# A change to a kernel

A Trainium2 kernel in Tile. Each change is traced through the code before it is run; then its result is given, and at the end why.

## The inputs

From the reference program:

~~~python
D_MODEL = 1024
BATCH = 1
SEQ = 512
DEPTH = 2
MEM_LEN = 256
EPS = 1e-6
NEG_INF = -1e30
FORCE_SCORE = 1e4
CONV_CH = 512
CONV_WIDTH = 31
NSA_HEADS = 8
NSA_KV_GROUPS = 2
NSA_HEAD_DIM = 64
CMP_BLOCK = 32
CMP_STRIDE = 16
CMP_HIDDEN = 256
SLC_BLOCK = 64
N_SELECT = 16
WINDOW = 512
NSA_QBLOCK = 64
MLA_HEADS = 4
Q_RANK = 384
KV_RANK = 256
QK_NOPE = 128
QK_ROPE = 64
V_DIM = 128
ROPE_THETA = 10000.0
ATTN_QBLOCK = 128
REL_BUCKETS = 32
REL_MAX_DIST = 128
XATTN_HEADS = 4
XATTN_HEAD_DIM = 128
FFN_HIDDEN = -(-8 * D_MODEL // (3 * 256)) * 256
IN_SIZES = (2 * CONV_CH, NSA_HEADS * NSA_HEAD_DIM, 6 * NSA_KV_GROUPS * NSA_HEAD_DIM, 3 * NSA_HEADS, Q_RANK, KV_RANK, QK_ROPE, 3 * D_MODEL)
IN_COLS = 2 * CONV_CH + NSA_HEADS * NSA_HEAD_DIM + 6 * NSA_KV_GROUPS * NSA_HEAD_DIM + 3 * NSA_HEADS + Q_RANK + KV_RANK + QK_ROPE + 3 * D_MODEL
kernel_name = 'hybrid_conformer_nsa_mla_block'
~~~

The reference program's inputs, by name, type and shape:

~~~text
x: float32 [1, 512, 1024]
mem: float32 [1, 256, 1024]
positions: int32 [1, 512]
rel_bias: float32 [32, 8]
norm_mix: float32 [2, 1024]
norm_xattn: float32 [2, 1024]
norm_mem: float32 [2, 1024]
norm_ffn: float32 [2, 1024]
norm_final: float32 [1024]
w_in: float32 [2, 1024, 6104]
conv_w: float32 [2, 31, 512]
conv_b: float32 [2, 512]
conv_ln_g: float32 [2, 512]
conv_ln_b: float32 [2, 512]
w_branch_conv: float32 [2, 512, 1024]
cmp_pos_k: float32 [2, 32, 64]
cmp_w1_k: float32 [2, 2048, 256]
cmp_b1_k: float32 [2, 256]
cmp_w2_k: float32 [2, 256, 64]
cmp_pos_v: float32 [2, 32, 64]
cmp_w1_v: float32 [2, 2048, 256]
cmp_b1_v: float32 [2, 256]
cmp_w2_v: float32 [2, 256, 64]
w_branch_nsa: float32 [2, 512, 1024]
mla_norm_q: float32 [2, 384]
mla_norm_kv: float32 [2, 256]
w_uq: float32 [2, 384, 768]
w_ukv: float32 [2, 256, 1024]
w_branch_mla: float32 [2, 512, 1024]
w_out: float32 [2, 1024, 1024]
w_xq: float32 [2, 1024, 512]
w_xkv: float32 [2, 1024, 1024]
w_xo: float32 [2, 512, 1024]
w_gate_up: float32 [2, 1024, 5632]
w_down: float32 [2, 2816, 1024]
~~~

## The kernel

This version passes the check below. Parts that the changes do not touch are left out, as marked.

~~~python
import math
from contextlib import ExitStack, nullcontext
from functools import partial
from itertools import chain, cycle, islice, product as pairs
import concourse.bass as bass
import concourse.tile as tile
from concourse import mybir
from concourse._compat import with_exitstack
F32 = mybir.dt.float32
F32R = mybir.dt.float32r
I32 = mybir.dt.int32
AF = mybir.ActivationFunctionType
OP = mybir.AluOpType
PSUM = bass.MemoryType.PSUM
DRAM = bass.MemoryType.DRAM
L = 2
T = 512
D = 1024
NT = T // 128
KD = D // 128
MEM = 256
EPS = 1e-6
NEG = -1e30
CH = 512
TAPS = 31
HEADS = 8
NCMP = 31
FFN = 2816
NBIAS = 640
Z_A, Z_B, Z_Q = 0, 512, 1024
Z_KC, Z_VC, Z_KS, Z_VS, Z_KW, Z_VW = 1536, 1664, 1792, 1920, 2048, 2176
Z_G, Z_CQ, Z_CKV, Z_KR = 2304, 2328, 2712, 2968
Z_M = 3032
def pieces(value, bits, n):
    out = []
    for _ in range(n - 1):
        e = math.frexp(value)[1]
        step = 2.0 ** (e - bits)
        part = math.floor(value / step) * step
        out.append(part)
        value -= part
    return out + [value]
@with_exitstack
def kernel_body(ctx, tc, x, mem, positions, rel_bias, norm_mix, norm_xattn, norm_mem, norm_ffn, norm_final,
# ... lines 45 to 50 left out
    low = ctx.enter_context(tc.tile_pool(name="low", bufs=1))
    cst = ctx.enter_context(tc.tile_pool(name="cst", bufs=1))
    sb = ctx.enter_context(tc.tile_pool(name="sb", bufs=1))
    odd = ctx.enter_context(tc.tile_pool(name="odd", bufs=1))
    ps = ctx.enter_context(tc.tile_pool(name="ps", bufs=1, space=PSUM))
    dr = ctx.enter_context(tc.tile_pool(name="dr", bufs=1, space=DRAM))
    BUFS = {"op": 36, "P": 6, "PTh": 2, "PTl": 2, "raw": 2, "wh": 3, "wl": 3, "o8": 1, "u": 2, "ca": 4, "BT": 2,
            "st": 16, "st2": 8, "gB": 1, "vec": 1, "kc": 1, "vc": 1, "g24": 1, "rst": 1, "vT": 1, "gm": 2}
    PBUFS = {"mm": 3, "pv": 1, "s": 2, "t": 2}
    ODD = {"u", "st2", "vT", "g24", "rst"}
    def new(tag, shape=(128, 512), dt=F32, name=None):
        return (odd if tag in ODD else sb).tile(list(shape), dt, name=name or tag, tag=tag, bufs=BUFS[tag])
    def bank(tag, name=None):
        return ps.tile([128, 512], F32, name=name or f"ps_{tag}", tag=tag, bufs=PBUFS[tag])
    def f(ap):
        return ap.bitcast(F32)
    end = object()
    def mm3(o, lh, ll, rh, rl, start, stop):
        nc.tensor.matmul(o, lh, rh, start=start, stop=False)
        nc.tensor.matmul(o, lh, rl, start=False, stop=False)
        tick(nc.tensor.matmul(o, ll, rh, start=False, stop=stop))
    def hilo(hi, lo, src, scale=None):
        if scale is None:
            nc.scalar.copy(hi, src)
            nc.vector.tensor_tensor(lo, src, f(hi), op=OP.subtract)
        else:
            nc.scalar.activation(hi, src, AF.Copy, scale=scale)
            nc.vector.scalar_tensor_tensor(lo, src, scale, f(hi), op0=OP.mult, op1=OP.subtract)
    def load(parts):
        raw = new("raw", (128, 2048))
        for view, src in parts(raw):
            nc.sync.dma_start(view, src)
        return raw
    def unit(src, shape):
        n = math.prod(shape)
        h = new("wh", (128, 1024), F32R)
        l = new("wl", (128, 1024), F32R)
        names = " ".join("abc"[:len(shape)])
        kw = dict(zip("abc", shape))
        hv = h[:, :n].rearrange(f"p ({names}) -> p {names}", **kw) if len(shape) > 1 else h[:, :n]
        lv = l[:, :n].rearrange(f"p ({names}) -> p {names}", **kw) if len(shape) > 1 else l[:, :n]
        hilo(hv, lv, src)
        return hv, lv
    def fm_blocks(w, cols, kt):
        per = 2048 // (kt * 128)
        for i in range(0, len(cols), per):
            c = cols[i:i + per]
            n = len(c)
            def parts(raw):
                rv = raw[:, :kt * n * 128].rearrange("p (k c) -> p k c", k=kt)
                j = 0
                while j < n:
                    e = j + 1
                    while e < n and c[e] == c[e - 1] + 128:
                        e += 1
                    yield (rv[:, :, j * 128:e * 128],
                           w[:, c[j]:c[j] + (e - j) * 128].rearrange("(k p) c -> p k c", p=128))
                    j = e
            raw = load(parts)
            rv = raw[:, :kt * n * 128].rearrange("p (k c) -> p k c", k=kt)
            for j in range(n):
                yield unit(rv[:, :, j * 128:(j + 1) * 128], (kt, 128))
    def fm_steps(o, wu, xs, kt, cols=((0, 512),)):
        wh, wl = wu
        for c0, c1 in cols:
            for k in range(kt):
                yield
                xh, xl = xs(k)
                mm3(o[:, c0:c1], wh[:, k, :], wl[:, k, :], xh[:, c0:c1], xl[:, c0:c1], k == 0, k == kt - 1)
    def run(steps):
        for _ in steps:
            pass
    def fm_gemm(*args):
        run(fm_steps(*args))
    mhalf = low.tile([128, 8], F32, name="mhalf")
    nc.vector.memset(mhalf, -0.5)
    warm = low.tile([128, 8], F32, name="warm")
    seen = low.tile([128, 1], F32, name="seen")
# ... lines 129 to 131 left out
    pos_i = low.tile([128, NT], I32, name="pos_i")
    pos_f = low.tile([128, NT], F32, name="pos_f")
    freq = low.tile([128, 56], F32, name="freq")
    ident = cst.tile([128, 128], F32, name="ident")
    ones = cst.tile([128, 128], F32, name="ones")
# ... lines 137 to 140 left out
    xd = dr.tile([T, D], F32, name="xd")
    vd = dr.tile([HEADS, NBIAS], F32, name="vd")
    md = dr.tile([4, 128, 2 * MEM], F32, name="md")
    hTh = cst.tile([128, KD, T], F32R, name="hTh")
    hTl = cst.tile([128, KD, T], F32R, name="hTl")
    def hx(k):
        return hTh[:, k, :], hTl[:, k, :]
    def rows_bcast(src, n):
        return bass.AP(tensor=src.tensor, offset=src.offset, ap=[[0, 128], [1, n]])
    def load_gain(vec):
        g = new("gB", (128, D))
        nc.scalar.dma_start(g, rows_bcast(vec, D))
        return g
    def rstd_of(ss, n):
        r = new("st", (128, 8), name="rs")
        if n == 2:
            nc.vector.scalar_tensor_tensor(r[:, 0:1], ss[:, 0:1], EPS, ss[:, 1:2], op0=OP.add, op1=OP.add)
        else:
            nc.vector.tensor_scalar(r[:, 0:1], ss[:, 0:1], EPS, None, op0=OP.add)
        latest["power"] = nc.gpsimd.tensor_tensor(r[:, 1:2], r[:, 0:1], mhalf[:, 0:1], op=OP.pow)
        return r[:, 1:2]
    def rstd_refined(ss):
        r = new("st", (128, 8), name="rs")
        v, s, a, t, w = (r[:, i:i + 1] for i in range(5))
        nc.vector.scalar_tensor_tensor(v, ss[:, 0:1], EPS, ss[:, 1:2], op0=OP.add, op1=OP.add)
        nc.scalar.activation(s, v, AF.Sqrt)
        nc.vector.reciprocal(a, s)
        nc.vector.scalar_tensor_tensor(t, a, v, a, op0=OP.mult, op1=OP.mult)
        nc.vector.scalar_tensor_tensor(w, t, -3.0, a, op0=OP.add, op1=OP.mult)
        return w
    def square(ss, halves, hn, i):
        hn[i] = new("P", name="hn")
        nc.scalar.activation(hn[i], halves[i], AF.Square, scale=1.0 / 32.0, accum_out=ss[:, i:i + 1])
    def second_squared(halves):
        ss, hn = new("st", (128, 8), name="ss"), {}
        square(ss, halves, hn, 1)
        return ss, hn
# ... lines 178 to 190 left out
    def turn(src, n):
        tp = bank("t")
        for c in range(n):
            nc.tensor.transpose(tp[:, c * 128:(c + 1) * 128], src[:, c * 128:(c + 1) * 128], ident)
        return tp
    def norm_to_hT(halves, g, t, keep=None):
        for turned in norm_then_turn(halves, g, t, keep):
            turned(None)
    def norm_then_turn(halves, g, t, keep=None, begun=None):
        def turned(i, h, product):
            with tc.issue_after(product.ins) if product else nullcontext():
                tp = turn(h, 4).rearrange("p (k c) -> p k c", k=4)
            if keep is not None:
                for dst, k in keep[i]:
                    nc.scalar.copy(dst[:, :, t * 128:(t + 1) * 128], tp[:, k:k + dst.shape[1], :])
            hilo(hTh[:, 4 * i:4 * i + 4, t * 128:(t + 1) * 128], hTl[:, 4 * i:4 * i + 4, t * 128:(t + 1) * 128], tp)
        return [partial(turned, i, h) for i, h in enumerate(norm_rows(halves, g, begun))]
    def turn_next(turns):
        for turned in turns.pop(0) if turns else ():
            turned(latest["product"])
    def first_tokens(x, g, raws):
        keep = tc.keep_in_program_order
        factors, hn, banks, ws = {}, {}, {}, {}
        def factor(t):
            ss = new("st", (128, 8), name="ss")
            hn[t] = [new("P", name="hn") for _ in range(2)]
            for c in range(2):
                keep(nc.scalar.activation(hn[t][c], x(t)[c], AF.Square, scale=1.0 / 32.0, accum_out=ss[:, c:c + 1]))
            r = new("st", (128, 8), name="rs")
            keep(nc.vector.scalar_tensor_tensor(r[:, 0:1], ss[:, 0:1], EPS, ss[:, 1:2], op0=OP.add, op1=OP.add))
            nc.gpsimd.tensor_tensor(r[:, 1:2], r[:, 0:1], mhalf[:, 0:1], op=OP.pow)
            factors[t] = r[:, 1:2]
        def normed(t, c):
            keep(nc.vector.scalar_tensor_tensor(hn[t][c], x(t)[c], factors[t], g[:, c * 512:(c + 1) * 512],
                                                op0=OP.mult, op1=OP.mult))
        def kept_split(hi, lo, src):
            keep(nc.scalar.copy(hi, src))
            keep(nc.vector.tensor_tensor(lo, src, f(hi), op=OP.subtract))
        def turned(t, c):
            k, s = slice(4 * c, 4 * c + 4), slice(t * 128, (t + 1) * 128)
            kept_split(hTh[:, k, s], hTl[:, k, s], turn(hn[t][c], 4).rearrange("p (k c) -> p k c", k=4))
        def weights(i):
            h, lo = (new(w, (128, 1024), F32R)[:, 0:688].rearrange("p (k c) -> p k c", k=2) for w in ("wh", "wl"))
            kept_split(h, lo, raws[i // 2][:, i % 2 * 2:i % 2 * 2 + 2, :])
            return [(2 * i + j, h[:, j, :], lo[:, j, :]) for j in range(2)]
# ... lines 236 to 258 left out
    def show(name, ap, view=None):
        if dbg is not None and name in dbg:
            dst = dbg[name] if view is None else view(dbg[name])
            nc.sync.dma_start(dst, ap)
    cosT = cst.tile([128, NT, 32], F32, name="cosT")
    sinT = cst.tile([128, NT, 32], F32, name="sinT")
    nsinT = cst.tile([128, NT, 32], F32, name="nsinT")
# ... lines 266 to 290 left out
    def bias_rows():
        rb = new("st", (128, 8), name="rb")[0:33]
        nc.vector.memset(rb, NEG)
        nc.sync.dma_start(rb[0:32], rel_bias)
        for c0, c1 in ((0, 512), (512, NBIAS)):
            oh = new("ca", name="oh")
            nc.sync.dma_start(oh[0:33, 0:c1 - c0], c_onehot[:, c0:c1])
            v = bank("s")
            nc.tensor.matmul(v[0:HEADS, 0:c1 - c0], rb, oh[0:33, 0:c1 - c0], start=True, stop=True)
            s = new("ca", name="vs")
            nc.vector.tensor_copy(s[0:HEADS, 0:c1 - c0], v[0:HEADS, 0:c1 - c0])
            nc.scalar.dma_start(vd[:, c0:c1], s[0:HEADS, 0:c1 - c0])
    def back(ap, first, step, n):
        return bass.AP(tensor=ap.tensor, offset=ap.offset + first, ap=[list(x) for x in ap.ap[:-1]] + [[-step, n]])
    def tm_gemm(accs, units, ks, kt, ahead, turns):
        held = []
        def run(group, t):
            for k, wh, wl in group:
                xh, xl = ks(k)
                xh, xl = xh[:, t * 128:(t + 1) * 128], xl[:, t * 128:(t + 1) * 128]
                o = accs[t][:, 0:wh.shape[-1]]
                nc.tensor.matmul(o, xh, wh, start=k == 0, stop=False)
                nc.tensor.matmul(o, xh, wl, start=False, stop=False)
                latest["product"] = nc.tensor.matmul(o, xl, wh, start=False, stop=k == kt - 1)
# ... lines 315 to 326 left out
    def stack_q(dst, src, odd, scale):
        a, b = (slice(64, 128), slice(0, 64)) if odd else (slice(0, 64), slice(64, 128))
        nc.scalar.activation(dst[a], src[a], AF.Copy, scale=scale)
        nc.vector.scalar_tensor_tensor(dst[b], src[a], scale, f(dst[a]), op0=OP.mult, op1=OP.subtract)
    def stack_k(da, db, src, second):
        r = slice(64, 128) if second else slice(0, 64)
        o = slice(0, 64) if second else slice(64, 128)
        nc.scalar.copy(da[r], src[r])
        nc.scalar.copy(da[o], src[r])
        nc.vector.tensor_tensor(db[r], src[r], f(da[r]), op=OP.subtract)
        nc.scalar.copy(db[o], db[r])
    def summed(l):
        W, V, O = w_gate_up[l], w_down[l], w_out[l]
        n, rows = FFN - 256, 64
        up = {i: dr.tile([512, n], F32, name=f"up{l}_{i}") for i in (0, 2)}
        down = {i: dr.tile([128, FFN // 256, 512], F32, name=f"down{l}_{i}") for i in range(4)}
        mixed = {i: dr.tile([128, D // 256, 512], F32, name=f"mixed{l}_{i}") for i in range(4)}
        def added(s, w):
            for dst, src in ((0, w[1][0]), (2, w[0][0]), (1, w[0][0]), (3, w[0][1])):
                if dst in s:
                    yield s[dst], src, None
            for dst, src in ((0, w[1][1]), (2, w[1][0]), (1, s[0]), (3, s.get(1))):
                if dst in s:
                    yield s[dst], src, OP.add
        def rows_of(V, sums):
            for j in range(V.shape[0] // 256):
                yield from added({i: t[:, j, :] for i, t in sums.items()},
                                 [[V[(2 * j + e) * 128:(2 * j + e + 1) * 128, o:o + 512] for e in range(2)]
                                  for o in (0, 512)])
        def steps():
            for r, c in pairs(range(0, 512, rows), (0, n // 2)):
                yield from added({i: t[r:r + rows, c:c + n // 2] for i, t in up.items()},
                                 [[W[q + r:q + r + rows, o + 256 + c:o + 256 + c + n // 2] for q in (0, 512)]
                                  for o in (0, FFN)])
            yield from rows_of(O, mixed)
            yield from rows_of(V, down)
        return up, down, mixed, steps()
    def combine(group):
        (b11, b12), (b21, b22) = (h[0:2] for h in group)
        tc.cur_priority += 100000
        nc.vector.tensor_tensor(b11, b11, b12, op=OP.subtract)
        nc.vector.tensor_tensor(b21, b22, b21, op=OP.subtract)
        nc.vector.tensor_tensor(b21, b21, b11, op=OP.add)
        nc.vector.tensor_tensor(b12, b22, b12, op=OP.subtract)
        tc.cur_priority -= 100000
    latest = {}
    paced = {"due": 0.0, "rate": 0.0, "issued": 0, "steps": iter(())}
    def tick(product):
        latest["product"] = product
        paced["due"] += paced["rate"]
        if paced["due"] >= 1.0:
            paced["due"] -= 1.0
            for dst, src, op in islice(paced["steps"], 1):
                paced["issued"] += 1
                d = nc.gpsimd.dma_start(dst, src, accum_op=op) if op else nc.gpsimd.dma_start(dst, src)
                tc.add_manual_dep(d.ins, product.ins.name, mybir.DependencyInfo(
                    mybir.DependencyClass.Sync, mybir.DependencyReason.DATA), reason="paced")
    def mix(l, x_src, g_mix, x_now, more_x, spill_x, turns, memory):
        W = w_in[l]
        def tm_load(k0, n=4, between=lambda: None):
            def parts(raw):
                rv = raw[:, :4 * 344].rearrange("p (k c) -> p k c", k=4)
                for k in range(0, 4, n):
                    for j, c0, c1 in ((0, Z_VS, Z_KW), (128, Z_VW, Z_CQ), (280, Z_KR, Z_M)):
                        yield (rv[:, k:k + n, j:j + c1 - c0],
                               W[(k0 + k) * 128:(k0 + k + n) * 128, c0:c1].rearrange("(k p) c -> p k c", p=128))
                    if k == 0:
                        between()
            return load(parts)[:, :4 * 344].rearrange("p (k c) -> p k c", k=4)
# ... lines 396 to 420 left out
        def x_units():
            n = KD // len(tm_raw)
            for i, rv in enumerate(tm_raw):
                for k in range(0, n, 2):
                    if l == 0 and i * n + k < 6:
                        continue
                    h, lo = unit(rv[:, k:k + 2, :], (2, 344))
                    yield [(i * n + k + j, h[:, j, :], lo[:, j, :]) for j in range(2)]
# ... lines 429 to 446 left out
        V = [new("op", (128, 4, 128), F32R, name="V") for t in range(NT)]
        def rope(dst, src, n, t):
            s4 = src.rearrange("p h (q d) -> p h q d", q=2)
            d4 = dst.rearrange("p h (q d) -> p h q d", q=2)
            tmp = new("P", name="rt")
            nc.vector.tensor_tensor(tmp[:, 0:n * 64].rearrange("p (h d) -> p h d", d=32),
                                    src.rearrange("p h (q d) -> p (h q) d", q=2),
                                    cosT[:, t, None, :].to_broadcast([128, 2 * n, 32]), op=OP.mult)
            nc.vector.tensor_tensor(d4[:, :, 0, :], s4[:, :, 1, :],
                                    nsinT[:, t, None, :].to_broadcast([128, n, 32]), op=OP.mult)
            nc.vector.tensor_tensor(d4[:, :, 1, :], s4[:, :, 0, :],
                                    sinT[:, t, None, :].to_broadcast([128, n, 32]), op=OP.mult)
            nc.vector.tensor_tensor(dst, dst, tmp[:, 0:n * 64].rearrange("p (h d) -> p h d", h=n), op=OP.add)
# ... lines 460 to 500 left out
        for i, wu in enumerate(fm_blocks(W, [Z_CQ, Z_CQ + 128, Z_CQ + 256, Z_CKV, Z_CKV + 128], KD)):
# ... lines 502 to 512 left out
        X = {}
# ... lines 514 to 516 left out
        def projected(then, *args):
            p = bank("mm")
            yield from fm_steps(p, next(blocks), hx, KD)
            then(p, *args)
# ... lines 521 to 541 left out
        def stacked_keys(p, b):
            for g in range(2):
                K2[b, g] = (new("op", dt=F32R), new("op", dt=F32R))
                stack_k(*K2[b, g], p, g == 1)
        def stacked_queries(p, h):
            for o in range(2):
                Q2[h + o] = new("op", dt=F32R)
                stack_q(Q2[h + o], p, o == 1, 0.125)
# ... lines 550 to 581 left out
        def ordered(part, ins):
            first[part] = ins
            if "biased" in first and 1 in first:
                tc.add_manual_dep(first.pop("biased").ins, first[1].ins.name, mybir.DependencyInfo(
                    mybir.DependencyClass.NoSync, mybir.DependencyReason.DATA), reason="behind the GELU")
# ... lines 587 to 631 left out
        def pump(n):
            for _ in range(n):
                next(filler, None)
        def until(part):
            while part not in done:
                next(filler)
        def braid(main, other):
            while True:
                for _ in range(2):
                    if next(main, end) is end:
                        return
                    yield
                if next(other, end) is not end:
                    yield
# ... lines 646 to 655 left out
        def queries(h0):
            wn = unit(rq[h0 // 2][:, :, :, 0:128], (3, 2, 128))
            for h in range(h0, h0 + 2):
                p = bank(next(idle))
                c = h - h0
                for k in range(3):
                    mm3(p, wn[0][:, k, c, :], wn[1][:, k, c, :], cqT[k][0], cqT[k][1], k == 0, k == 2)
                qn[h] = (new("op", dt=F32R), new("op", dt=F32R))
                hilo(qn[h][0], qn[h][1], p)
# ... lines 665 to 671 left out
            def weights(c0):
                w = new("wh", (128, 1024), F32R), new("wl", (128, 1024), F32R)
                for k in range(2):
                    hilo(w[0][:, k * 512:(k + 1) * 512].rearrange("p (h c) -> p h c", h=4),
                         w[1][:, k * 512:(k + 1) * 512].rearrange("p (h c) -> p h c", h=4), rv[:, k, :, c0:c0 + 128])
                wk.append(w)
# ... lines 678 to 685 left out
        def keys(h):
            p = bank(next(idle))
            for k in range(2):
                c = slice(k * 512 + h * 128, k * 512 + (h + 1) * 128)
                mm3(p, wk[0][0][:, c], wk[0][1][:, c], ckvT[k][0], ckvT[k][1], k == 0, k == 1)
            kn[h] = (new("op", dt=F32R), new("op", dt=F32R))
            kf = new("P", name="kf")
            nc.vector.tensor_tensor(kf, p, rk, op=OP.mult)
            hilo(kn[h][0], kn[h][1], kf)
        def values():
            for t in range(NT):
                p = bank(next(idle))
                s = slice(t * 128, (t + 1) * 128)
                for k in range(2):
                    c = slice(k * 512, (k + 1) * 512)
                    mm3(p, ckvT[k][0][:, s], ckvT[k][1][:, s], wk[1][0][:, c], wk[1][1][:, c], k == 0, k == 1)
                Vm[t] = (new("op", dt=F32R), new("op", dt=F32R))
                hilo(Vm[t][0], Vm[t][1], p, rst[:, 4 + t:5 + t])
# ... lines 704 to 708 left out
        def head_scores(h):
            P = [None] * NT
            for i in range(NT - 1, -1, -1):
                n = (i + 1) * 128
                q = slice(i * 128, (i + 1) * 128)
                S = bank("s")
# ... lines 715 to 773 left out
        def conv_swish(m):
            tp = bank("mm")
            for t in range(NT):
                nc.tensor.transpose(tp[:, t * 128:(t + 1) * 128], cn[t][:, m * 128:(m + 1) * 128], ident)
            y = new("ca", name="cy")
            th = new("u", (128, T + TAPS - 1), name="cth")
            nc.scalar.activation(y, tp, AF.Identity, bias=lb[:, m:m + 1], scale=lg[:, m:m + 1])
            nc.scalar.activation(th[:, 0:T], tp, AF.Tanh, bias=hb[:, 4 + m:5 + m], scale=hb[:, m:m + 1])
            nc.vector.scalar_tensor_tensor(y, th[:, 0:T], 1.0, y, op0=OP.add, op1=OP.mult)
            cS.append((new("op", dt=F32R), new("op", dt=F32R)))
            hilo(cS[m][0], cS[m][1], y, 0.5)
        def split4(src):
            r = []
            for k in range(4):
                r.append((new("op", dt=F32R), new("op", dt=F32R)))
                hilo(r[k][0], r[k][1], src[k])
            return r
        acc = []
        fin = []
        def keep_mix(m, y):
            if m % 4 == 0:
                fin.append([[new("op", (128, 2, 256), dt, name="mix") for dt in (F32, F32, F32R, F32R)] for _ in range(2)])
            d = [v[:, m % 4 // 2, :] for v in fin[-1][m % 2]]
            for i in range(2):
                q = slice(i * 256, (i + 1) * 256)
                nc.vector.tensor_tensor(d[i], acc[m][:, q], y[:, q], op=OP.add)
            hilo(d[2], d[3], d[0], 0.5)
            if m % 4 == 3:
                combine(fin[-1])
        def merge_steps(b, w, act):
            blocks = fm_blocks(W, [Z_M + b * D + 128 * m for m in range(KD)], KD)
            def gate():
                p = bank("mm")
                yield from fm_steps(p, next(blocks), hx, KD)
                gt = new("gm")
                nc.scalar.activation(gt, p, AF.Tanh, scale=0.5)
                ahead.append(gt)
            ahead = []
            yield from gate()
            for m in range(KD):
# ... lines 814 to 824 left out
                for k in range(4):
                    yield
                    mm3(y, wh[:, k, e:e + 128], wl[:, k, e:e + 128], act[k][0], act[k][1], k == 0, k == 3)
                gt = ahead.pop(0)
                if b == 2:
                    acc.append(new("op", name="acc"))
# ... lines 831 to 840 left out
        def begin(g, i):
            if g not in tables:
                tables[g] = []
                for r in range(2):
                    tab = new("gB" if g == 1 and r == 0 else "BT", (128, 2, 512))
                    nc.sync.dma_start(tab, bass.AP(tensor=vd.tensor, offset=vd.offset + (4 * g + 2 * r) * NBIAS,
                                                   ap=[[1, 128], [NBIAS, 2], [1, 512]]))
                    tables[g].append(tab)
            return g24[:, i, g * 12:(g + 1) * 12].rearrange("p (h b) -> p h b", b=3), tables[g]
        def compressed_scores(g, i):
# ... lines 851 to 854 left out
            S = bank("s")
# ... lines 856 to 858 left out
            A = new("P", name="Pc")
# ... lines 860 to 882 left out
        def branch_scores(g, i, b, hs):
# ... lines 884 to 889 left out
            r = new("st", (128, 8), name="sr")
            m = len(hs)
            P = []
            for h0 in range(0, m, per):
                group = range(h0, min(h0 + per, m))
                S = bank("s")
# ... lines 896 to 916 left out
        def compressed_mix(g, i, P):
# ... lines 918 to 922 left out
            hilo(pc[0:32], pc[32:64], tp[0:32])
            def product():
                until("values")
                pump(2)
                pvs[g, i] = bank("pv")
                nc.tensor.matmul(pvs[g, i], vc[:, g, :], pc, start=True, stop=False)
            yield product
        def branch_mix(g, i, b, hs, P):
            m = len(hs)
            per = 4 // m
            for j0 in range(0, i + 1, per):
# ... lines 934 to 942 left out
                def products(js=js, ph=ph, pl=pl):
                    o = pvs[g, i][:, hs[0] * 128:(hs[0] + m) * 128]
                    last = b == 1 and js[-1] == i and hs[-1] == 3
                    for j in js:
                        c = slice((j - js[0]) * m * 128, (j - js[0] + 1) * m * 128)
                        nc.tensor.matmul(o, V[j][:, 2 * b + g, :], ph[:, c], start=False, stop=False)
                        nc.tensor.matmul(o, V[j][:, 2 * b + g, :], pl[:, c], start=False, stop=last and j == i)
                    if last:
                        mixture(g, i)
                yield products
        def mixture(g, i):
            q = slice(i * 128, (i + 1) * 128)
            pv = pvs[g, i]
            if not o_nsa:
                o_nsa.append(new("o8", (128, 4, T), name="o_nsa"))
            half = new("P", name="oh")
            nc.scalar.copy(half[0:64], pv[64:128])
            hv = half.rearrange("p (m o c) -> p m o c", m=2, o=2)
            vv = pv.rearrange("p (m o c) -> p m o c", m=2, o=2)
            for o in range(2):
                nc.vector.tensor_tensor(o_nsa[0][o * 64:(o + 1) * 64, 2 * g:2 * g + 2, q], vv[0:64, :, o, :],
                                        hv[0:64, :, o, :], op=OP.add)
        def work():
# ... lines 966 to 981 left out
            p = bank("mm")
            yield from braid(fm_steps(p, next(blocks), hx, KD), cmp_v)
            yield from cmp_v
            next(out_v)
# ... lines 986 to 994 left out
            jobs = {84 + 3 * t: (conv_stats, t) for t in range(NT)} | {99 + 3 * m: (conv_swish, m) for m in range(4)}
            for n, _ in enumerate(chain(merge_steps(2, w_branch_mla[l], o_mla), merge_steps(0, w_branch_conv[l], cS))):
                if n in jobs:
                    yield
# ... lines 999 to 1003 left out
        queries(2)
        kv_raw = load(lambda raw: [(raw.rearrange("p (k c) -> p k c", k=2),
                                    w_ukv[l].rearrange("(k p) c -> p k c", p=128))])
        filler = work()
        means = bank(next(idle))
        for i, q in enumerate(sq):
            for t in range(NT):
                nc.tensor.matmul(means[:, i * 4 + t:i * 4 + t + 1], q[:, t * 128:(t + 1) * 128], ones[:, 0:1],
# ... lines 1012 to 1029 left out
        qpe = [None] * 4
        def turned(m):
            tp = bank(next(idle))
            for t in range(NT):
                nc.tensor.transpose(tp[:, t * 128:(t + 1) * 128], qrot[t][:, m * 128:(m + 1) * 128], ident)
            for o in range(2):
                qpe[2 * m + o] = new("op", dt=F32R)
                stack_q(qpe[2 * m + o], tp, o == 1, 1.0)
        for h in range(4):
            pump(2)
            keys(h)
            if h < 2:
                turned(h)
        values()
        units = [(head_scores, head_mix, (h,)) for h in range(4)]
# ... lines 1045 to 1052 left out
        def start(n):
            nonlocal started
            while started < min(n, len(units)):
                P = None
                scores, _, args = units[started]
                for P in scores(*args):
                    yield
                ready.append(P)
                started += 1
        paced["rate"] = 0.17
        for _ in start(1):
            pump(3)
        def products():
            pass
        for u, (_, mix, args) in enumerate(units):
            if u == 4:
                paced["rate"] = 0.235
# ... lines 1070 to 1079 left out
        run(filler)
        acts = split4([o_nsa[0][:, k, :] for k in range(4)])
        rows = memory(vT[:, 173:181])
        for n, _ in enumerate(merge_steps(1, w_branch_nsa[l], acts)):
            if n % 16 == 4:
                next(rows, None)
        return fin
    def raw_halves():
        return cycle([v[:, i] for v in [new("raw", (128, 2, 1024)) for _ in range(2)] for i in range(2)])
    def row_units(w, kt):
        places = raw_halves()
        for k in range(kt):
            v = next(places)
            nc.sync.dma_start(v, w[k * 128:(k + 1) * 128, :])
            h, lo = unit(v, (1024,))
            yield k, h, lo
    def residual(acts, kt, w, xs, after, tail=2, then={}):
        tags = ("t", "t", "s", "s", "mm", "mm", "mm", "pv")
        accs = [bank(tag) for tag in tags]
        held = []
        def tokens(a, t):
            if len(a.shape) == 3:
                return a[:, t // 2, t % 2 * 128:(t % 2 + 1) * 128]
            return a[:, t * 128:(t + 1) * 128]
        def run(group, t):
            for c in range(2):
                for k, wh, wl in group:
                    xh, xl = (tokens(a, t) for a in acts(k))
                    o = accs[2 * t + c]
                    r = slice(c * 512, (c + 1) * 512)
                    nc.tensor.matmul(o, xh, wh[:, r], start=k == 0, stop=False)
                    nc.tensor.matmul(o, xh, wl[:, r], start=False, stop=False)
                    tick(nc.tensor.matmul(o, xl, wh[:, r], start=False, stop=k == kt - 1))
        for u in row_units(w, kt):
            then.get(u[0], lambda: None)()
            held.append(u)
            if len(held) > tail:
                g = [held.pop(0)]
                for t in range(NT):
                    run(g, t)
        for t in range(NT):
            run(held, t)
            for c in range(2):
                nc.vector.tensor_tensor(xs[t][c], xs[t][c], accs[2 * t + c], op=OP.add)
            after(t)
    def load_x(src, xs, tiles=range(NT), queues=(nc.sync, nc.sync)):
        for t in tiles:
            hs = []
            for c in range(2):
                h = new("op", name="x")
                latest["x"] = queues[c].dma_start(h, src[t * 128:(t + 1) * 128, c * 512:(c + 1) * 512])
                hs.append(h)
            xs.append(hs)
        return xs
    def block_residual(W, sums, kept, split, xs, more_x, before, after, turns, hold, joined=False):
        N = len(kept)
        low = slice(0, 512), slice(512, 1024)
        quarters = W.rearrange("(j e p) c -> e p j c", e=2, p=128)
        b11, b12, b21, b22 = ([k[e][i] for k in kept] for e in range(2) for i in range(2))
        e11, e21 = ([(k[e][2], k[e][3]) for k in kept] for e in range(2))
        def fourth(n):
            v = new("P", (128, 2, 256), name="t2")[:, 0:b11[n].shape[1], :]
            nc.vector.scalar_tensor_tensor(v, b11[n], -1.0, b22[n], op0=OP.mult, op1=OP.subtract)
            return split(v, 2, n)
        parts = [(quarters[0][:, :, low[0]], lambda n: None), (quarters[1][:, :, low[0]], fourth),
                 (sums[1], lambda n: split(b12[n], 3, n)), (sums[2], lambda n: split(b21[n], 4, n)),
                 (quarters[1][:, :, low[1]], lambda n: split(b11[n], 5, n)), (sums[0], lambda n: split(b22[n], 6, n)),
                 (sums[3], lambda n: None)]
        tags = (("t", "t"), ("s", "s"), ("mm", "mm"), ("mm", "pv"), ("t", "t"), ("s", "s"), ("mm", "mm"))
        if joined:
            tags = (("s", "s"), None, ("mm", "mm"), ("mm", "pv"), ("s", "s"), ("mm", "mm"), None)
        U = [None] * 2
        last_sums = []
        def add(o, a, b, op=OP.add):
            nc.vector.tensor_tensor(o, a, b, op=op)
        def later(o, a, op=OP.add):
            tc.cur_priority += 0 if joined else 100000
            add(o, o, a, op)
            tc.cur_priority -= 0 if joined else 100000
        def done(i, t, p):
            x, y = xs[t], xs[2 + t]
            if joined and i in (0, 5):
                U[t] = new("op", name="U")
                nc.scalar.copy(U[t], p)
                if i == 5:
                    def minus(t=t, y=y):
                        add(y[1], y[1], U[t], OP.subtract)
                        before(2 + t)
# ... lines 1168 to 1181 left out
            elif i == 4:
                add(x[1], x[1], p, OP.subtract)
                after(t)
            elif i == 5:
                add(y[0], y[0], p)
                add(y[1], y[1], p, OP.subtract)
                before(2 + t)
            else:
                add(y[0], y[0], p)
                after(2 + t)
        nj = W.shape[0] // 256
        side = e11
        places = latest["places"] = raw_halves()
        for i, (w, ahead) in enumerate(parts):
            goes_on = joined and i in (1, 6)
            kw = {"skip_group_check": True} if goes_on else {}
            accs = accs if goes_on else [bank(tag) for tag in tags[i]]
            then = []
            def run(n, u, t):
                for k in range(u[0].shape[1]):
                    j = 2 * n + k
                    xh, xl = (v[:, k, t * 128:(t + 1) * 128] for v in side[n])
                    nc.tensor.matmul(accs[t], xh, u[0][:, k, :], start=j == 0 and not goes_on, stop=False, **kw)
                    nc.tensor.matmul(accs[t], xh, u[1][:, k, :], start=False, stop=False, **kw)
                    tick(nc.tensor.matmul(accs[t], xl, u[0][:, k, :], start=False, stop=j == nj - 1, **kw))
            held = []
            for n in range(N):
                j = 2 * n
                m = min(2, nj - j)
                v = next(places).rearrange("p (k c) -> p k c", k=2)[:, 0:m]
                nc.sync.dma_start(v, w[:, j:j + m, :])
                held.append((n, unit(v, (m, 512))))
                then.append(ahead(n))
                if i == 6 and n == N - 1:
                    for minus in last_sums:
                        minus()
                if n + hold < N:
                    for t in range(2):
                        run(*held[0], t)
                    held = []
                elif i < 6 or n == N - 1:
                    for t in range(2):
                        for h in held:
                            run(*h, t)
                        if i == 6 and t == 0 and N == 2:
                            turn_next(turns)
                    held = []
                if i == 5 and n in (2, 3):
                    turn_next(turns)
            if i == 0:
# ... lines 1232 to 1236 left out
            else:
                side = then
    def spill(xs):
        for t in range(NT):
            for c in range(2):
                nc.gpsimd.dma_start(xd[t * 128:(t + 1) * 128, c * 512:(c + 1) * 512], xs[t][c])
    xin = x[0]
    x_src = xin
    xs = load_x(xin, [], (0,), (nc.sync, nc.scalar))
    with tc.issue_after(latest["x"].ins):
        g_mix = load_gain(norm_mix[0])
        asked = nc.scalar.dma_start(ident, c_ident)
# ... lines 1249 to 1252 left out
    for l in range(L):
        mT = []
        def memory(g_mem):
# ... lines 1256 to 1265 left out
            for i in range(4):
# ... lines 1267 to 1288 left out
                yield
        fin = mix(l, x_src, g_mix, lambda t: xs[t], lambda tiles: load_x(xin, xs, tiles), lambda: spill(xs), turns, memory)
        xs = []
        def mx(k):
            return [w[:, (k % 2) * 256:(k % 2 + 1) * 256] for w in mT[k // 2]]
        g_x = load_gain(norm_xattn[l])
        begun = {}
        def second(t):
            begun[t] = second_squared(xs[t])
        def normed(t):
            turns.append(norm_then_turn(xs[t], g_x, t, begun=begun.get(t)))
        def mix_home(i, n):
            if i > 4:
                k = 4 * (i - 5) + 2 * n
                return [h[:, k:k + 2, 256:512] for h in (hTh, hTl)]
            return [new(tag, (128, 2, 256), F32R, name="side") for tag in (("PTh", "PTl") if i == 4 else ("op", "op"))]
        def mix_split(v, i, n):
            h, lo = mix_home(i, n)
            hilo(h, lo, v, 0.5)
            return h, lo
        paced["rate"] = 0.0
        block_residual(w_out[l], mix_sums, fin, mix_split, xs, lambda: load_x(x_src, xs), second, normed, turns, 2,
                       True)
        show(f"xmix{l}_0", xs[0][0])
        paced["rate"] = 0.17
        kx = [(new("PTh", dt=F32R, name="kx"), new("PTl", dt=F32R, name="kx")) for _ in range(2)]
        for h, wu in enumerate(fm_blocks(w_xkv[l], [128 * h for h in range(4)], KD)):
            p = bank("mm")
            for k in range(KD):
                a, b = mx(k)
                mm3(p[:, 0:256], wu[0][:, k, :], wu[1][:, k, :], a, b, k == 0, k == KD - 1)
            c = slice((h % 2) * 256, (h % 2 + 1) * 256)
            hilo(kx[h // 2][0][:, c], kx[h // 2][1][:, c], p[:, 0:256])
            turn_next(turns)
        qx = []
        blocks = fm_blocks(w_xq[l], [128 * h for h in range(4)], KD)
        def queries():
            p = bank("mm")
            fm_gemm(p, next(blocks), hx, KD)
            qx.append((new("op", dt=F32R, name="qx"), new("op", dt=F32R, name="qx")))
            hilo(qx[-1][0], qx[-1][1], p)
        sc = 128 ** -0.5
        def probabilities(m):
            P = []
            for i in range(NT):
                q = slice(i * 128, (i + 1) * 128)
                S = bank("s")
# ... lines 1336 to 1353 left out
            return P
        ox = []
        def mixed(m, P):
            for o in range(2):
                h = 2 * m + o
                pv = bank("pv")
                for t in range(2):
# ... lines 1361 to 1366 left out
                    hc = slice(h * 128, (h + 1) * 128)
                    mm3(pv, vx[t][0][:, hc], vx[t][1][:, hc], ph, pl, t == 0, t == 1)
                ox.append((new("op", dt=F32R, name="ox"), new("op", dt=F32R, name="ox")))
                hilo(ox[h][0], ox[h][1], pv)
        g_f = load_gain(norm_ffn[l])
        queries()
        queries()
        queries()
        P0 = probabilities(0)
        queries()
        vx = [(new("op", dt=F32R, name="vx"), new("op", dt=F32R, name="vx")) for _ in range(2)]
        pm = [bank("mm"), bank("mm")]
        for k0 in range(0, KD, 4):
            raw = load(lambda raw: [(raw.rearrange("p (k c) -> p k c", k=4),
                                     w_xkv[l][k0 * 128:(k0 + 4) * 128, 512:1024].rearrange("(k p) c -> p k c", p=128))])
            rv = raw.rearrange("p (k c) -> p k c", k=4)
            for k1 in range(0, 4, 2):
                wh, wl = unit(rv[:, k1:k1 + 2, :], (2, 512))
                for k2 in range(2):
                    k = k0 + k1 + k2
                    a, b = mx(k)
                    for t in range(2):
                        s = slice(t * 128, (t + 1) * 128)
                        mm3(pm[t], a[:, s], b[:, s], wh[:, k2, :], wl[:, k2, :], k == 0, k == KD - 1)
        for t in range(2):
            hilo(vx[t][0], vx[t][1], pm[t])
        mixed(0, P0)
        P1 = probabilities(1)
        mixed(1, P1)
        hlow = new("o8", (128, 4, 512), name="hlow")
        hhigh = [new("BT", (128, 2, 512), name="hhigh") for _ in range(2)]
        keep = [[(hlow, 0)], [(hhigh[0], 0), (hhigh[1], 2)]]
        paced["rate"] = 0.0
        residual(lambda k: ox[k], 4, w_xo[l], xs, lambda t: norm_to_hT(xs[t], g_f, t, keep))
        for t in range(NT):
            for c in range(2):
                nc.sync.dma_start(xd[t * 128:(t + 1) * 128, c * 512:(c + 1) * 512], xs[t][c])
        show(f"xx{l}_0", xs[0][0])
        last = l == L - 1
        assert paced["issued"] >= 96
        paced["rate"] = 0.11
        g_next = load_gain(norm_final if last else norm_mix[l + 1])
        plain = iter(["op"] * 12 + ["u"] * 2 + ["o8"] * 4 + ["BT"] * 4)
        halved = iter(["op"] * 8 + ["ca"] * 4 + ["PTh", "PTl"] * 2 + ["gm"] * 2 + ["h"] * 4)
        quarter = iter([h[:, k:k + 2, 256:512] for h in (hTh, hTl) for k in (0, 2)])
        shared = {"o8": [], "BT": []}
        def home(tags, dt):
            tag = next(tags)
            if tag == "h":
                return next(quarter)
            if tag in shared:
                if not shared[tag]:
                    n = 4 if tag == "o8" else 2
                    t = new(tag, (128, n, 2, 256), dt, name="a4")
                    shared[tag] += [t[:, i] for i in range(n)]
                return shared[tag].pop(0)
            if tag == "u":
                return new("u", (128, T + TAPS - 1), dt, name="au")[:, 0:T].rearrange("p (j c) -> p j c", j=2)
            return new(tag, (128, 2, 256), dt, name="a")
        kept = []
        def act_slot(m):
            if m % 4 == 0:
                kinds = [(plain, F32)] * 2 + [(halved, F32R)] * 2
                if m + 4 <= FFN // 128:
                    group = [[home(*kind) for kind in kinds] for _ in range(2)]
                else:
                    group = [[t[:, i:i + 1, :] for t in (home(*kind) for kind in kinds[::2]) for i in range(2)]
                             for _ in range(2)]
                kept.append(group)
            return [v[:, m % 4 // 2, :] for v in kept[-1][m % 2]]
        def keep_act(m, a, b, sign=1.0):
            d = act_slot(m)
            for i in range(2):
                q = slice(i * 256, (i + 1) * 256)
                nc.vector.scalar_tensor_tensor(d[i], a[:, q], sign, b[:, q], op0=OP.mult, op1=OP.mult)
            hilo(d[2], d[3], d[0])
            if m % 4 == 3 or m == FFN // 128 - 1:
                combine(kept[-1])
        q0, q1 = slice(0, 256), slice(256, 512)
        rT = [[None] * 4 for _ in range(4)]
        def token_sums(kk):
            k2 = slice(2 * kk, 2 * kk + 2)
            r11, r12 = hlow[:, k2, q0], hlow[:, k2, q1]
            r21, r22 = hhigh[kk][:, :, q0], hhigh[kk][:, :, q1]
            t = [new("P", (128, 2, 256), name="t") for _ in range(4)]
            tc.cur_priority += 100000
            nc.vector.tensor_tensor(t[0], r11, r12, op=OP.subtract)
            nc.vector.tensor_tensor(t[2], r22, r12, op=OP.subtract)
            nc.vector.scalar_tensor_tensor(t[1], t[0], -1.0, r22, op0=OP.mult, op1=OP.subtract)
            nc.vector.scalar_tensor_tensor(t[3], t[1], -1.0, r21, op0=OP.mult, op1=OP.subtract)
            for i in range(4):
                h, lo = new("op", (128, 2, 256), F32R, name="rh"), new("op", (128, 2, 256), F32R, name="rl")
                hilo(h, lo, t[i])
                for k in range(2):
                    rT[i][2 * kk + k] = h[:, k, :], lo[:, k, :]
            tc.cur_priority -= 100000
        token_sums(0)
        cols = [0, 128, FFN, FFN + 128]
        pg = {}
        for i, wu in enumerate(fm_blocks(w_gate_up[l], cols, KD)):
            m = i % 2
            p = bank("mm")
            fm_gemm(p, wu, hx, KD, ((0, 256), (256, 512)))
            if i < 2:
                s = new("P", name="sg")
                act_ins = nc.scalar.activation(s, p, AF.Silu)
                pg[m] = s
                if i == 0:
                    with tc.issue_after(act_ins.ins):
                        token_sums(1)
            else:
                keep_act(m, pg[m], p)
        def columns(w, c, k0, k1):
            return w[k0 * 128:k1 * 128, c:c + 256].rearrange("(k p) c -> p k c", p=128)
        def product(o, w, j, xs4):
            c = slice(j * 128, (j + 1) * 128)
            for k in range(4):
                xh, xl = xs4(k)
                mm3(o, w[0][:, k, c], w[1][:, k, c], xh, xl, k == 0, k == 3)
        def twice(v):
            return v[:, None, :].to_broadcast([128, 2, 256])
        def halves(v):
            return v.rearrange("p (a b) -> p a b", a=2)
        x11 = lambda k: (hTh[:, k, q0], hTl[:, k, q0])
        x21 = lambda k: (hTh[:, 4 + k, q0], hTl[:, 4 + k, q0])
        x22 = lambda k: (hTh[:, 4 + k, q1], hTl[:, 4 + k, q1])
        side = lambda i: lambda k: rT[i][k]
        W = w_gate_up[l]
        raws = raw_halves()
        def fetch(w, c, k0):
            v = next(raws).rearrange("p (k c) -> p k c", k=4)
            nc.sync.dma_start(v, columns(w, c, k0, k0 + 4))
            return v
        def split(v):
            return unit(v, (4, 256))
        for m in range(2, FFN // 128, 2):
# ... lines 1503 to 1510 left out
            for j in range(2):
                product(p1[j][:, q0], u, j, x11)
                nc.scalar.copy(g[j][:, q0], p1[j][:, q0])
            s01 = fetch(sums[0], c - 256, 0)
            u = split(s01)
            for j in range(2):
                product(p75[j][:, q1], u, j, side(0))
            gate1 = fetch(W, c, 4)
            u = split(gate1)
            nc.vector.tensor_tensor(s01, s01, gate0, op=OP.add)
            for j in range(2):
                product(p26[j][:, q0], u, j, x21)
            u = split(s01)
            nc.vector.tensor_tensor(gate1, gate1, s01, op=OP.add)
            for j in range(2):
                product(p26[j][:, q1], u, j, side(1))
                nc.vector.tensor_tensor(halves(ka[j]), halves(p26[j]), twice(g[j][:, q0]), op=OP.add)
            u = split(gate1)
            for j in range(2):
                product(p43[j][:, q1], u, j, x22)
            u = split(fetch(sums[2], c - 256, 0))
            for j in range(2):
                product(p75[j][:, q0], u, j, side(2))
                nc.vector.tensor_tensor(halves(kb[j]), halves(p75[j]), twice(ka[j][:, q1]), op=OP.add)
                nc.vector.tensor_tensor(ka[j][:, q1], p75[j][:, q1], kb[j][:, q0], op=OP.add)
                nc.scalar.activation(ka[j][:, q0], ka[j][:, q0], AF.Silu)
            u = split(fetch(W, FFN + c, 4))
            for j in range(2):
                product(p43[j][:, q0], u, j, side(3))
                nc.vector.tensor_tensor(g[j], p43[j], kb[j], op=OP.add)
                nc.scalar.activation(g[j][:, q1], g[j][:, q1], AF.Silu)
                keep_act(m + j, g[j], ka[j], -1.0)
        assert not list(paced["steps"])
        if not last:
            sums, next_down, mix_sums, paced["steps"] = summed(1)
            paced["issued"], paced["rate"] = 0, 0.0
            def before(t):
                pass
            def after(t):
                turns.append(norm_then_turn(xs[t], g_next, t, begun=begun.get(t)))
        else:
            def before(t):
                begun[t] = second_squared(xs[t])
                scaled[t] = new("ca", name="xg")
                if t == 2:
                    nc.vector.tensor_tensor(scaled[t], xs[t][1], g_next[:, 512:1024], op=OP.mult)
                else:
                    nc.vector.scalar_tensor_tensor(scaled[t], xs[t][1], -0.5, g_next[:, 512:1024], op0=OP.mult, op1=OP.mult)
                    nc.scalar.activation(warm[:, 0:1], begun[t][0][:, 1:2], AF.Sqrt)
            def after(t):
                rows = slice(t * 128, (t + 1) * 128)
                if t < 2:
                    for c, h in enumerate(norm_rows(xs[t], g_next)):
                        nc.sync.dma_start(out[0, rows, c * 512:(c + 1) * 512], h)
                    return
                ss, hn = begun[t]
                square(ss, xs[t], hn, 0)
                r = rstd_of(ss, 2) if t == 2 else rstd_refined(ss)
                nc.vector.scalar_tensor_tensor(hn[0], xs[t][0], r, g_next[:, 0:512], op0=OP.mult, op1=OP.mult)
                if t == 2:
                    nc.vector.tensor_scalar(g_next[:, 0:512], g_next[:, 0:512], -0.5, None, op0=OP.mult)
                nc.sync.dma_start(out[0, rows, 0:512], hn[0])
                nc.scalar.activation(hn[1], scaled[t], AF.Copy, scale=r)
                nc.scalar.dma_start(out[0, rows, 512:1024], hn[1])
        xs, begun, scaled = [], {}, {}
        def down_split(v, i, n):
            h, lo = (new("op", (128, 2, 256), F32R, name=n)[:, 0:v.shape[1], :] for n in ("th", "tl"))
            hilo(h, lo, v)
            return h, lo
        block_residual(w_down[l], down_sums, kept, down_split, xs, lambda: load_x(xd, xs), before, after, turns,
                       3 if last else 2)
        if not last:
# ... lines 1583 to 1585 left out
_INS = ['x', 'mem', 'positions', 'rel_bias', 'norm_mix', 'norm_xattn', 'norm_mem', 'norm_ffn', 'norm_final',
        'w_in', 'conv_w', 'conv_b', 'conv_ln_g', 'conv_ln_b', 'w_branch_conv',
        'cmp_pos_k', 'cmp_w1_k', 'cmp_b1_k', 'cmp_w2_k', 'cmp_pos_v', 'cmp_w1_v', 'cmp_b1_v', 'cmp_w2_v',
        'w_branch_nsa', 'mla_norm_q', 'mla_norm_kv', 'w_uq', 'w_ukv', 'w_branch_mla', 'w_out',
        'w_xq', 'w_xkv', 'w_xo', 'w_gate_up', 'w_down']
_OUTS = [((1, T, D), 'float32')]
def constants():
# ... lines 1593 to 1609 left out
def kernel(**inputs):
# ... lines 1611 to 1618 left out
    for name, a in given.items():
        a = _np.ascontiguousarray(a)
        arrays[f"in_{name}_dram"] = a
        args.append(nc.dram_tensor(f"in_{name}_dram", a.shape, _mybir.dt.from_np(a.dtype), kind="ExternalInput").ap())
    for i, (shape, dtype) in enumerate(_OUTS):
        dt = _mybir.dt.from_np(_np.dtype(dtype))
        args.append(nc.dram_tensor(f"out_{i}_dram", shape, dt, kind="ExternalOutput").ap())
# ... lines 1626 to 1630 left out
~~~

## The check

Each version is built for the chip and then run in the instruction-level simulator with its race detector on. The run must end, and the outputs must be finite and agree with the reference within bounds. A version can fail by a data race, a semaphore race, a deadlock, NaN or inf, wrong values, a read of memory that it has not written, or a refusal by the build. The simulator fills memory that was never written with NaN and refuses most reads of bytes that still belong to an earlier tile. Tile gives a tile its slot at its first write; tiles of one tag take their slots in the order in which the code first writes them, while other ready work may be reordered; a deadlock over slots is found when the kernel is built.

## Change 1, to the kernel above

~~~diff
--- before.py
+++ after.py
@@ -1110,6 +1110,8 @@
                     nc.tensor.matmul(o, xh, wh[:, r], start=k == 0, stop=False)
                     nc.tensor.matmul(o, xh, wl[:, r], start=False, stop=False)
                     tick(nc.tensor.matmul(o, xl, wh[:, r], start=False, stop=k == kt - 1))
+                    made[t].append(latest["product"])
+        made = [[] for _ in range(NT)]
         for u in row_units(w, kt):
             then.get(u[0], lambda: None)()
             held.append(u)
@@ -1121,7 +1123,7 @@
             run(held, t)
             for c in range(2):
                 nc.vector.tensor_tensor(xs[t][c], xs[t][c], accs[2 * t + c], op=OP.add)
-            after(t)
+            after(t, made[t][-2 * len(held):])
     def load_x(src, xs, tiles=range(NT), queues=(nc.sync, nc.sync)):
         for t in tiles:
             hs = []
@@ -1397,7 +1399,14 @@
         hhigh = [new("BT", (128, 2, 512), name="hhigh") for _ in range(2)]
         keep = [[(hlow, 0)], [(hhigh[0], 0), (hhigh[1], 2)]]
         paced["rate"] = 0.0
-        residual(lambda k: ox[k], 4, w_xo[l], xs, lambda t: norm_to_hT(xs[t], g_f, t, keep))
+        held_turns = []
+        def normed_f(t, made):
+            for n in ((2, 2) if t == 2 else (0, 1) if t == 3 else ()):
+                held_turns[0].pop(0)(made[n])
+            if t > 1:
+                held_turns.pop(0)
+            held_turns.append(norm_then_turn(xs[t], g_f, t, keep))
+        residual(lambda k: ox[k], 4, w_xo[l], xs, normed_f)
         for t in range(NT):
             for c in range(2):
                 nc.sync.dma_start(xd[t * 128:(t + 1) * 128, c * 512:(c + 1) * 512], xs[t][c])
@@ -1466,7 +1475,10 @@
         for i, wu in enumerate(fm_blocks(w_gate_up[l], cols, KD)):
             m = i % 2
             p = bank("mm")
-            fm_gemm(p, wu, hx, KD, ((0, 256), (256, 512)))
+            for n, _ in enumerate(fm_steps(p, wu, hx, KD, ((0, 256), (256, 512)))):
+                if i == 0 and n in (6, 8):
+                    for turned in held_turns.pop(0):
+                        turned(latest["product"] if n == 6 else None)
             if i < 2:
                 s = new("P", name="sg")
                 act_ins = nc.scalar.activation(s, p, AF.Silu)
~~~

### Trace

1. The diff, hunk by hunk.
- Hunk 1: inside `residual`, `run` appends `latest["product"]` to `made[t]` after every third matmul. `made` is a list of four Python lists.
- Hunk 2: `after(t)` becomes `after(t, made[t][-2 * len(held):])`.
- Hunk 3: the lambda calling `norm_to_hT` becomes `normed_f`. It keeps the turn closures in `held_turns` and runs them later. This touches PSUM tag "t", SBUF tag "P", and `hTh`, `hTl`, `hlow`, `hhigh`.
- Hunk 4: the first gate/up block walks `fm_steps`. It runs one held pair at n == 6 and one at n == 8.

2. Does `made` hold what the callback indexes? `kt` is 4 and `tail` is 2. Units 0 and 1 are run alone for every t, giving `made[t]` 2 + 2 entries. The final `run(held, t)` with units 2 and 3 adds four: (c0,k2), (c0,k3), (c1,k2), (c1,k3). `len(held)` is 2, so the slice is `[-4:]`, exactly those four. `made` is bound before the first `run` call, so the closure resolves. `tick` stores the product in `latest` before the append. Indices 0, 1 and 2 exist.

3. The callback by hand.
- t = 0: empty tuple; `held_turns` = [T0].
- t = 1: [T0, T1].
- t = 2: T0's two closures are popped, each with `made[2]` = (c1,k2). The emptied list is popped and T2 is appended, giving [T1, T2].
- t = 3: T1's closures run behind (c0,k2) and (c0,k3), giving [T2, T3].

`norm_then_turn` builds its list eagerly, so the norm rows are traced at once and only the turning is held. `hlow` and `hhigh` are therefore written only for tokens 0 to 255 when `residual` returns.

4. Can the turns find PSUM banks? `accs` takes t, t, s, s, mm, mm, mm, pv. T0's turns are traced after the adds that read `accs[0]` and `accs[1]`, so both "t" banks can be freed by earlier work. The `issue_after` edges name matmuls already traced, on the tensor queue. No backward edge arises.

5. Do the gate/up matmuls read `hTh` after it is written? `fm_steps` yields before each `mm3`. Columns (0, 256) are n = 0..7, columns (256, 512) are n = 8..15. The loop body at n = 6 runs T2, writing tokens 256 to 383. At n = 8 it runs T3, writing tokens 384 to 511, before the first `mm3` on columns 256 to 511 is traced. Trips 0 to 7 read only tokens 0 to 255, written by T0 and T1. This use of `hTh` and `hTl` is sound.

6. Who else reads what the held turns write? `turned` does more than fill `hTh`: with `keep` it runs `nc.scalar.copy(dst[:, :, t * 128:(t + 1) * 128], tp[:, k:k + dst.shape[1], :])` into `hlow` (closure 0), `hhigh[0]` and `hhigh[1]` (closure 1). The reader is `token_sums(kk)`:
- `r11, r12 = hlow[:, k2, q0], hlow[:, k2, q1]`
- `r21, r22 = hhigh[kk][:, :, q0], hhigh[kk][:, :, q1]`

Here q1 is 256 to 511, the tokens of T2 and T3.

7. Where are the calls? `token_sums(0)` stands before `cols = [...]`, ahead of the loop, and no hunk moves it. `token_sums(1)` stands after the i = 0 block's Silu, when all sixteen steps and both held pairs have been traced, so it is fine. For `token_sums(0)`, the first instruction is `tensor_tensor(t[0], r11, r12, op=OP.subtract)`. It reads `hlow[:, 0:2, 256:512]`. The writers of those bytes are T2 closure 0 (256:384) and T3 closure 0 (384:512), traced at n = 6 and n = 8 afterwards. The second reads `r22` = `hhigh[0][:, :, 256:512]`, in the same state.

8. Could the raised priority save it? `tc.cur_priority += 100000` changes which ready work goes first, not the recorded dependencies. These come from trace order: the T2 and T3 copies are later writers of bytes that `token_sums(0)` reads, so they are made to wait for the reads. The read before the write is enforced, not merely possible.

9. What lies in those bytes? `hlow` is a fresh tile of tag "o8" with one slot, last used by `o_nsa` in the mix. `hhigh[0]` is a fresh "BT" tile in a slot that served a bias table. The new tiles own their slots from the first copies, but nothing has written their columns 256 to 511. Those bytes still carry earlier tiles' data. The read is of memory this tile never wrote, in layer 0 already.

10. Could slots of tag "P" jam the build first? P has 6. T2 and T3 hold four norm tiles when `token_sums(0)` asks for four more: `t[0]` and `t[2]` take the two left. `t[1]` waits for T2's first tile, whose remaining readers are transposes into a "t" bank behind the n = 6 matmul. That matmul needs weights, `hTh` and an "mm" bank, nothing from `token_sums(0)`. The T2 copy into `hlow` waits for the reads by `t[0]` and `t[2]`, which have slots. T2's closure 1 has the second "t" bank, so `t[3]` gets a slot as well. On these lines no cycle closes; the rows inside `norm_rows` are left out and are not guessed at.

11. Are the operands legal? Transposes write PSUM, scalar copies read PSUM into SBUF, and `tensor_tensor` has both inputs in SBUF; nothing new in kind appears. Pacing is off here (`paced["rate"] = 0.0`), so no DMA is moved by the residual's ticks.

12. Weighing. The `made` indices, banks and `hTh` columns hold. The certain fault is `token_sums(0)` reading `hlow` and `hhigh[0]` columns 256 to 511 before their copies, on every schedule. Without detection it would give finite wrong sums, but the simulator refuses a read of bytes left by an earlier tile, which comes first. The slot pressure on P is only a possible fault. The forecast is a read of unwritten or foreign bytes.

Verdict before the run: it reads memory that it has not written, or goes out of bounds (chance of passing: 3 in 100).

### Result

The version read memory that it had not written, or went out of bounds.

~~~text
RuntimeError: Attempt to read data for sbuf tensor hlow_6154 (id: 891) accessed memory that's potentially conflicting with
  - mT_4873 (line 62, id: 705)
~~~

## Trying a fix

Steps 6, 7 and 9 found it: `token_sums(0)` reads `hlow_6154` before T2 and T3 are turned. The message names `mT_4873` as the bytes' earlier owner, where step 9 expected `o_nsa`. The repair must trace `token_sums(0)` behind both held pairs and keep the turns held.

~~~diff
--- before.py
+++ after.py
@@ -1470,5 +1470,4 @@
                     rT[i][2 * kk + k] = h[:, k, :], lo[:, k, :]
             tc.cur_priority -= 100000
-        token_sums(0)
         cols = [0, 128, FFN, FFN + 128]
         pg = {}
@@ -1480,4 +1479,6 @@
                     for turned in held_turns.pop(0):
                         turned(latest["product"] if n == 6 else None)
+                    if n == 8:
+                        token_sums(0)
             if i < 2:
                 s = new("P", name="sg")
~~~

At n == 8 all four tokens are in `hlow` and `hhigh`, so every read of `token_sums(0)` has a traced writer. Its four "P" tiles still come before `sg`, and its eight "op" tiles before those of `token_sums(1)`, so slot order per tag stays as before. It needs no later matmul, so no cycle over slots is expected. The left-out rows of `norm_rows` remain a small risk. Chance of passing: 88 in 100.

The patched version passed the check.

The run confirms that the race detector and the value check accept the patched order; the patched version was not run on a chip. The patch cures the fault and keeps both held pairs at n == 6 and n == 8. It gives up tracing `token_sums(0)` ahead of the first gate/up block, as any version that holds both pairs until n == 6 and n == 8 must, since its sums read what T2 and T3 write. The branch that calls `token_sums(1)` could be another place for it (not run).

## Why change 1 failed

The deciding rule comes from the language and the code: dependencies follow the order in which the code writes accesses, so a copy written after a read waits for that read and cannot supply it. Before the change, `norm_to_hT` turned each token block at once, inside `residual`, which protected these reads.

A chip would be harmed: `t[0]`, `t[1]` and `t[2]` would be formed from another tile's data, `t[3]` would take it over from `t[1]`, and all four would pass into `rT` (not run).

The trace in hindsight. The forecast was right. Steps 6 to 8 decided it: the `keep` copies, the place of `token_sums(0)` before the loop, and dependencies that priority does not alter.

Step 9 is false in "last used by `o_nsa` in the mix": by the message the bytes had a later owner, since `memory` is stepped after `acts` is split from `o_nsa`. Its conclusion, another tile's bytes, stands.

The counts hold on recount: four entries in the slice, `(c1,k2)` for `made[2]`, sixteen steps, six P slots.

The first result settles step 10's doubt about a jam while building, since that version reached a simulated read. The pass shows the same for the patched version, in which `token_sums(0)` asks for its four P tiles after the held turns. Step 10's "behind the n = 6 matmul" is off by one: `fm_steps` yields before each `mm3`, so at n == 6 `latest["product"]` is the last matmul of trip 5. Nothing in the forecast rests on it. Step 11's "`tensor_tensor` has both inputs in SBUF" holds for `token_sums` but not for the held turns: there `hilo` subtracts `f(hi)` from `tp`, which lies in PSUM. One PSUM input is legal and the same instruction stood before the change, so the step's conclusion stands.

To carry over. When a closure is deferred, list for each buffer it fills every reader that needs its data, and check that each stands after the new call place; here the matmul operand `hTh` was covered and the kept copies `hlow` and `hhigh[0]` were not.
